# A change to a kernel

A Trainium2 kernel in Tile for eight cores. Each change is traced through the code before it is run; then its result is given, and at the end why.

## The inputs

From the reference program:

~~~python
D_MODEL = 1024
BATCH = 1
SEQ = 1024
DEPTH = 2
CHUNK = 64
N_MIXERS = 2
FOX_HEADS = 8
FOX_HEAD_DIM = D_MODEL // FOX_HEADS
Q_BLOCK = 128
RET_HEADS = 4
RET_QK_DIM = D_MODEL // RET_HEADS
RET_V_DIM = 2 * D_MODEL // RET_HEADS
D_FF = -(-8 * D_MODEL // (3 * 256)) * 256
ROPE_BASE = 10000.0
EPS = 1e-6
N_FOX_LAYERS = (DEPTH + 1) // 2
N_RET_LAYERS = DEPTH // 2
kernel_name = "fox_retnet_interleaved_trunk"
_drawn_inputs = setup_float32
def setup_float32(seed: int = 0) -> dict:
    key = jax.random.key(0)
    ks = jax.random.split(key, 12)
    f32 = jnp.float32
    x = jax.random.normal(ks[0], (BATCH, SEQ, D_MODEL), f32)
    norm_mix = 1.0 + 0.02 * jax.random.normal(ks[1], (DEPTH, D_MODEL), f32)
    norm_ffn = 1.0 + 0.02 * jax.random.normal(ks[2], (DEPTH, D_MODEL), f32)
    fox_w_in = jax.random.normal(ks[3], (N_FOX_LAYERS, D_MODEL, 3 * D_MODEL + FOX_HEADS), f32) * D_MODEL ** -0.5
    fox_b_f = 3.0 + 0.5 * jax.random.normal(ks[4], (N_FOX_LAYERS, FOX_HEADS), f32)
    fox_w_out = jax.random.normal(ks[5], (N_FOX_LAYERS, D_MODEL, D_MODEL), f32) * D_MODEL ** -0.5
    ret_w_in = jax.random.normal(ks[6], (N_RET_LAYERS, D_MODEL, 6 * D_MODEL), f32) * D_MODEL ** -0.5
    ret_w_out = jax.random.normal(ks[7], (N_RET_LAYERS, 2 * D_MODEL, D_MODEL), f32) * (2 * D_MODEL) ** -0.5
    ffn_w_in = jax.random.normal(ks[8], (DEPTH, D_MODEL, 2 * D_FF), f32) * D_MODEL ** -0.5
    ffn_w_out = jax.random.normal(ks[9], (DEPTH, D_FF, D_MODEL), f32) * D_FF ** -0.5
    final_norm = 1.0 + 0.02 * jax.random.normal(ks[10], (D_MODEL,), f32)
    return {"x": x, "norm_mix": norm_mix, "norm_ffn": norm_ffn,
            "fox_w_in": fox_w_in, "fox_b_f": fox_b_f, "fox_w_out": fox_w_out,
            "ret_w_in": ret_w_in, "ret_w_out": ret_w_out,
            "ffn_w_in": ffn_w_in, "ffn_w_out": ffn_w_out, "final_norm": final_norm}
def setup_float32(seed=0):
    import zlib
    import numpy as np
    out = dict(_drawn_inputs(seed))
    spreads = {}
    factors = {}
    for name, (base, spread) in spreads.items():
        noise = np.random.default_rng([zlib.crc32(name.encode()), seed]).standard_normal(out[name].shape)
        drawn = base * np.exp(spread * noise) if base else spread * noise
        out[name] = __import__('jax').numpy.asarray(drawn.astype(out[name].dtype))
    for name, factor in factors.items():
        out[name] = (out[name] * factor).astype(out[name].dtype)
    return out
def setup_inputs():
    return {k: jnp.asarray(v).astype(jnp.bfloat16) for k, v in setup_float32(0).items()}
~~~

## The kernel

This version passes the check below. Parts that the changes do not touch are left out, as marked.

~~~python
import contextlib
import numpy as np
import ml_dtypes
from concourse import mybir
import concourse.bass as bass
BF = mybir.dt.bfloat16
F32 = mybir.dt.float32
I32 = mybir.dt.int32
A = mybir.AluOpType
AF = mybir.ActivationFunctionType
ET = mybir.EngineType
G8 = [list(range(8))]
NCH = 4
UT = 256
NT = 2
NH = 4
HW = 256
FF = 352
def input_shard_spec():
    e = ("core_a", "core_b", "hbm")
    return {
        "fox_w_out": (None, e, None),
        "ffn_w_out": (None, e, None),
        "ret_w_out": (None, e, None),
    }
def _consts():
    b16 = ml_dtypes.bfloat16
    ident = np.eye(128, dtype=b16)
    k = np.arange(128)
    pair = np.where((k[:, None] // 64 == k[None, :] // 64) & (k[:, None] % 16 == k[None, :] % 16), 1.0 / 1024, 0.0).astype(np.float32)
    inv = 10000.0 ** (-np.arange(128, dtype=np.float32) / np.float32(128))
    ang = np.arange(1024, dtype=np.float32)[None, :] * inv.astype(np.float32)[:, None]
    cs = np.stack([np.cos(ang), np.sin(ang)], 1).astype(b16)
    lg = np.log((1.0 - 2.0 ** (-5.0 - np.arange(4))).astype(np.float32)).astype(np.float64)
    u = np.arange(1024)[None, :]
    p = np.arange(128)[:, None]
    ok = (u // 64) >= (p // 64)
    dec = np.stack([np.concatenate([np.where(ok, np.exp(l * np.abs(u - p)), 0.0)[:, :256], np.exp(l * u[:, :256]) + 0.0 * p], 1) / 16.0
                    for l in lg]).astype(b16)
    kd = np.stack([np.concatenate([np.exp(-l * (128 * np.arange(6)[None, :] + p)), np.exp(l * 256 * np.arange(4)[None, :]) + 0.0 * p], 1)
                   for l in lg]).astype(np.float32)
    cmask = np.where(np.arange(128)[None, :] <= np.arange(128)[:, None], 0.0, -1e30).astype(np.float32)
    ones2 = np.zeros((128, 2, 2), np.float32)
    ones2[:, 0, 0] = 1.0 / 512
    ones2[:, 1, 1] = 1.0 / 512
    sel = np.zeros((8, 16, 130), np.float32)
    for c in range(8):
        for r in range(8):
            if r // 2 == c // 2:
                sel[c, 2 * r, :128] = 1.0
                sel[c, 2 * r, 128] = 1.0
                sel[c, 2 * r + 1, 129] = 1.0
    hsel = np.zeros((8, 40, 128), np.float32)
    for c in range(8):
        hsel[c, c] = hsel[c, 32 + c] = 1.0
    return dict(hsel=hsel.astype(b16), ident=ident, pair=pair, cs=cs, dec=dec, kd=kd, cmask=cmask, ones2=ones2.astype(b16), sel=sel.astype(b16))
SHIFT = []
class VT:
    def __init__(s, pool, shape, dt, tag, bufs, psum=False):
        s.pool, s.shape, s.dt, s.tag, s.bufs, s.psum = pool, shape, dt, tag, bufs, psum
        s.real = None
        s.hist = []
        s.nops = 0
        s.state = 0
        s.done = 0
        s.end = 0.0
        s.idx = None
    def ap(s):
        if s.real is None and s.psum == "bank":
            n = int(np.prod(s.shape[1:]))
            b, dt = s.pool[s.tag][s.slot]
            if s.dt != dt:
                b = b.bitcast(s.dt)
            b = b[0:s.shape[0], 0:n]
            if len(s.shape) > 2:
                ax = " ".join("abcde"[:len(s.shape) - 1])
                b = b.rearrange(f"p ({ax}) -> p {ax}", **{"abcde"[i]: d for i, d in enumerate(s.shape[1:])})
            s.real = b
        if s.real is None:
            s.real = s.pool.tile(s.shape, s.dt, name="t_" + s.tag, tag=s.tag, bufs=s.bufs)
        return s.real
    def __getitem__(s, k):
        return s.ap()[k]
class Op:
    __slots__ = ("eng", "dur", "fn", "deps", "nd", "succ", "vts", "prio", "prio0", "tab", "lat", "lat0", "end", "start", "est", "on", "bus")
class Prog:
    def __init__(s):
        s.ops = []
        s.tags = {}
        s.cuts = [0]
    def cut(s):
        if s.cuts[-1] != len(s.ops):
            s.cuts.append(len(s.ops))
    def tile(s, pool, shape, dt, tag, bufs, psum=False):
        v = VT(pool, shape, dt, tag, bufs, psum)
        lst = s.tags.setdefault(tag, [])
        v.idx = len(lst)
        lst.append(v)
        return v
    def op(s, eng, dur, fn, r=(), w=(), tab=None, lat=0.0, prio=None, bus=None):
        o = Op()
        o.eng = eng if isinstance(eng, tuple) else (eng,)
        o.dur = dur if isinstance(dur, dict) else {e: dur for e in o.eng}
        o.fn, o.tab, o.lat, o.bus = fn, tab, lat, bus
        o.prio0 = len(s.ops) if prio is None else prio
        o.lat0 = lat
        deps, vts = {}, []
        for acc, wr in ((r, False), (w, True)):
            for a in acc:
                vt, key = a if isinstance(a, tuple) else (a, None)
                for (k2, o2, wr2) in vt.hist:
                    if o2 is not o and (wr or wr2) and (key is None or k2 is None or key == k2):
                        deps[id(o2)] = o2
                vt.hist.append((key, o, wr))
                if vt not in vts:
                    vts.append(vt)
                    vt.nops += 1
        o.vts = vts
        o.deps = list(deps.values())
        o.succ = []
        for d in o.deps:
            d.succ.append(o)
        o.nd = len(o.deps)
        o.end = o.start = None
        o.est = 0.0
        s.ops.append(o)
        return o
    def schedule(s, shift=()):
        stage = -1
        for i, o in enumerate(s.ops):
            if stage + 1 < len(s.cuts) and i == s.cuts[stage + 1]:
                stage += 1
            o.nd, o.est, o.lat = len(o.deps), 0.0, o.lat0
            o.prio = o.prio0 if o.prio0 < 1 else o.prio0 + (shift[stage] if stage < len(shift) else 0)
        for lst in s.tags.values():
            for v in lst:
                v.state = v.done = 0
                v.end = 0.0
        free = {}
        live = {t: 0 for t in s.tags}
        freed = {t: [] for t in s.tags}
        banks = {}
        bus = 0.0
        nxt = {t: 0 for t in s.tags}
        cur_tab = [None]
        ready = [o for o in s.ops if o.nd == 0]
        order = []
        SEM = 0.12
        def slot_time(o):
            t = 0.0
            need = {}
            for v in o.vts:
                if v.state == 0:
# ... lines 154 to 160 left out
                    if used > v.bufs:
                        t = max(t, sorted(freed[v.tag])[n - 1] + SEM)
            return t
        while len(order) < len(s.ops):
            cand = []
            for o in ready:
                st = slot_time(o)
                if st is None:
                    continue
                for e in o.eng:
                    t = max(o.est, st, free.get(e, 0.0))
                    if e == "ACT" and o.tab and cur_tab[0] != o.tab:
                        t += 1.3
                    cand.append((t, o.prio, e, o))
            if not cand:
                raise RuntimeError("schedule stuck: " + str([(o.eng, [v.tag for v in o.vts]) for o in ready][:12]))
            best = {}
            for c in cand:
                t0 = best.get(c[2])
                if t0 is None or c[0] < t0:
                    best[c[2]] = c[0]
            e = min(best, key=lambda k: best[k])
            t0 = best[e]
            t, _, e, o = min((c for c in cand if c[2] == e and c[0] <= t0 + 1e-6), key=lambda c: c[1])
            if len(o.eng) > 1:
                alts = [c for c in cand if c[3] is o]
                t, _, e, o = min(alts, key=lambda c: c[0] + o.dur[c[2]])
            if e == "ACT" and o.tab:
                cur_tab[0] = o.tab
            o.start, o.on = t, e
            o.end = t + o.dur[e]
            free[e] = o.end
            if o.bus is not None:
                hw = e == "SP"
                bus = max(bus, o.end + (0.65 if o.prio == -1 else 1.2 if hw else 0.5)) + o.bus
                o.lat = bus - o.end + (0.7 if o.prio == -1 else 1.7 if hw else 0.25)
            for v in o.vts:
                if v.state == 0:
                    v.state = 1
                    live[v.tag] += 1
                    if v.psum == "bank":
                        bk = banks.setdefault(v.tag, [(0.0, i) for i in range(v.bufs)])
                        bk.sort()
                        v.slot = bk.pop(0)[1]
                    if live[v.tag] + len(freed[v.tag]) > v.bufs:
                        freed[v.tag].remove(min(freed[v.tag]))
                    if not v.psum:
                        nxt[v.tag] += 1
                v.done += 1
                v.end = max(v.end, o.end + o.lat)
                if v.done == v.nops:
                    v.state = 2
                    if v.psum == "bank":
                        banks[v.tag].append((v.end, v.slot))
                    live[v.tag] -= 1
                    freed[v.tag].append(v.end)
            ready.remove(o)
            for q in o.succ:
                l = 0.0 if (e == "PE" and q.eng == ("PE",)) else SEM + (0.1 if e == "PE" else 0.0)
                q.est = max(q.est, o.end + o.lat + l)
                q.nd -= 1
                if q.nd == 0:
                    ready.append(q)
# ... lines 224 to 226 left out
def kernel(tc, ins, outs):
    nc = tc.nc
    V, S, T, SY, PL = nc.vector, nc.scalar, nc.tensor, nc.sync, nc.gpsimd
    C = {k: nc.inline_tensor(v, name="cst_" + k) for k, v in _consts().items()}
    x, out = ins["x"], outs[0]
    P = Prog()
    with contextlib.ExitStack() as st:
# ... lines 234 to 236 left out
        def W(shape, dt, tag):
            return P.tile(wp, shape, dt, tag, 1)
        def Z(shape, dt, tag, bufs=1):
            if tag in bank:
                return P.tile(bank, shape, dt, tag, len(bank[tag]), psum="bank")
            return P.tile(sp, shape, dt, tag, bufs)
        def PS(shape, tag, dt=F32):
            return P.tile(bank, shape, dt, tag, len(bank[tag]), psum="bank")
        bank = {t: [(pp.tile([128, 512], F32, name=f"{t}{i}")[:], F32) for i in range(n)] for t, n in (("mm", 5), ("acc", 1), ("sm", 2))}
        FX = wp.tile([128, 16384], BF, name="FX")
        at = 0
        for t, n, sz in (("sb", 3, 2048), ("P", 3, 1024), ("PT", 3, 1024), ("negc", 1, 2048), ("vt", 4, 256)):
            bank[t] = [(FX[:, at + i * sz:at + (i + 1) * sz], BF) for i in range(n)]
            at += n * sz
        after = []
        def load(vt, dst, src, mb, eff=1.0, w=None, late=False, now=None):
            if late:
                P.op("POOL", 0.06, lambda: PL.memset(late(), 0.0), r=list(after), w=[w or vt])
                P.op("SP", 0.36, lambda: SY.dma_start(out=dst(), in_=src), w=[w or vt], bus=mb / (0.33 * eff))
                return
            if now:
                S.dma_start(out=dst(), in_=src)
            P.op("SP", 0.36, (lambda: None) if now else (lambda: SY.dma_start(out=dst(), in_=src)), w=[w or vt],
                 bus=mb / (0.36 * eff), prio=-1)
        cols = lambda n: n / 960.0
        dv1 = lambda n: 0.065 + n / 960.0
        dv2 = lambda n: 0.065 + n / 1920.0
        ac = lambda n: 0.06 + n / 1200.0
        pe = lambda n: n / 1950.0
        ident = W([128, 128], BF, "ident")
        load(ident, lambda: ident[:], C["ident"][:], 0.06, now="act")
        grow = W([32, 128], BF, "grow")
        load(grow, lambda: grow[0:16, :], ins["norm_mix"].rearrange("n (d p) -> (n d) p", p=128), 0.01, w=(grow, 0), now="act")
# ... lines 270 to 279 left out
        wfox = W([128, 8, 384], BF, "wfox")
        fw = ins["fox_w_in"][0].rearrange("(k p) f -> p k f", p=128)
        def load_fox(i, **kw):
            load(wfox, (lambda i=i: wfox[:, :, i * 128:(i + 1) * 128]), fw[:, :, bass.ds(pid * 128 + i * 1024, 128)],
                 0.26, 0.5, w=(wfox, i), **kw)
# ... lines 285 to 340 left out
        def load_gfin():
            P.op("POOL", 0.06, lambda: PL.memset(gfin[:, 0:1], 0.0), r=list(after), w=[gfin])
            for t in range(NT):
                for h in range(NH):
                    P.op("SP", 0.4, (lambda t=t, h=h: SY.dma_start(
                        out=gfin[t * 64 + h * 16:t * 64 + h * 16 + 16, :],
                        in_=ins["final_norm"][h * HW:(h + 1) * HW].partition_broadcast(16))), w=[(gfin, t * 4 + h)], bus=0.03)
# ... lines 348 to 356 left out
        xres = [W([128, HW], F32, f"xres{c}") for c in range(NCH)]
        def evac(vo, fo, vi, fi, n, ro=None):
            o = P.op(("ACT", "DVE"), {"ACT": ac(n), "DVE": dv1(n)}, None, r=[vi], w=[ro or vo])
            o.fn = lambda: (S.copy if o.on == "ACT" else V.tensor_copy)(fo(), fi())
        mhalf = W([128, NCH], F32, "mhalf")
        P.op("POOL", 0.1, lambda: PL.memset(mhalf[:], -0.5), w=[mhalf])
        def scaled(vo, fo, vi, fi, vs, fs, n, dve):
            o = P.op(("ACT", "DVE"), {"ACT": ac(n) + .1, "DVE": dve}, None, r=[vi, vs], w=[vo])
            o.fn = lambda: (S.activation(fo(), fi(), AF.Copy, scale=fs()) if o.on == "ACT"
                            else V.tensor_scalar(fo(), fi(), fs(), None, A.mult))
        eps = W([128, 1], F32, "eps")
        P.op("POOL", 0.1, lambda: PL.memset(eps[:], 1e-6), w=[eps])
        def rsqrt(src, fsrc, n, floor=None, add=None, p0=0, p1=128):
            v = P.tile(sp, [128, n], F32, f"rv{n}", 8, psum=True)
            y = P.tile(sp, [128, n], F32, f"rs{n}", 8, psum=True)
            if add is not None:
                P.op("DVE", .07, lambda: V.tensor_scalar(v[p0:p1], fsrc(), add(), 1024e-6, A.add, A.add), r=[src], w=[v])
            elif floor is None:
                P.op("DVE", .07, lambda: V.tensor_scalar(v[p0:p1], fsrc(), 1e-6, None, A.add), r=[src], w=[v])
            else:
                P.op("DVE", .07, lambda: V.tensor_scalar(v[p0:p1], fsrc(), floor, 1e-6, A.max, A.add), r=[src], w=[v])
            P.op("POOL", .535, lambda: PL.tensor_tensor(y[p0:p1], v[p0:p1], mhalf[p0:p1, 0:n], A.pow), r=[v, mhalf], w=[y])
            return y
        def norm_scale(c, t=None):
            p0, p1 = (0, 128) if t is None else (t * 64, t * 64 + 64)
            sq = Z([128, HW], BF, "sq", 2)
            ss = Z([128, 1], F32, "ss", 4)
            P.op("ACT", ac(HW) + .13, lambda: S.activation(sq[p0:p1], xres[c][p0:p1], AF.Square, accum_out=ss[p0:p1]),
                 r=[(xres[c], t)], w=[sq, ss])
            ps = PS([128, 1], "sm")
            P.op("PE", .15, lambda: T.matmul(ps[p0:p1], lhsT=pair[p0:p1, p0:p1], rhs=ss[p0:p1], start=True, stop=True),
                 r=[pair, ss], w=[ps])
            return rsqrt(ps, lambda: ps[p0:p1], 1, p0=p0, p1=p1)
        hT = [W([128, 8, 8, 32], BF, f"hT{c}") for c in range(NCH)]
# ... lines 391 to 397 left out
        semi = [0]
        def send(dst, fdst, src, fsrc, bus, rk=None, wk=None, extra=(), **kw):
            k = semi[0]
            semi[0] += 1
            def fn():
                cc = ccb[0]
                inc = cc.remote_dma_broadcast_einops(fdst(), fsrc(), remote_sem=cc.sems[k], **kw)
                cc.wait_inc(cc.sems[k], inc, acquire=[fdst()])
            P.op("POOL", .1, fn, r=([src] if rk is None else [(src, k_) for k_ in rk]) + list(extra), w=[dst if wk is None else (dst, wk)], bus=bus)
        def norm_gather(c, n):
# ... lines 408 to 416 left out
            for b in range(NT):
                P.op("DVE", dv1(128), (lambda b=b: V.tensor_tensor(
                    hs[:, :, b, :].rearrange("p h (a t) -> p t h a", t=NT),
                    tp[:, b],
                    gT[:, n * 8 + b:n * 8 + 8:NT].unsqueeze(1).unsqueeze(3).to_broadcast([128, NT, NH, 16]),
                    A.mult)), r=[tp, gT], w=[(hs, b)])
            send(hT[c], lambda: hT[c][:].rearrange("p r d k -> p r (d k)"), hs,
                 lambda: hs[:].rearrange("p h b k -> p (h b k)"), 1.46, repeat="R p c -> S p R c")
        def exchange(c, snd, first=False, t=None, pe_sum=False):
# ... lines 426 to 436 left out
            if pe_sum:
                ps = PS([128, HW], "mm")
                def sm():
                    for r in range(8):
                        T.matmul(ps[p0:p1], lhsT=ident[p0:p1, p0:p1], rhs=rv_[p0:p1, r, :], start=(r == 0), stop=(r == 7))
                P.op("PE", 8 * pe(HW), sm, r=[k, ident], w=[ps])
                P.op("DVE", dv1(HW), lambda: V.tensor_add(xres[c][p0:p1], x0[1](), ps[p0:p1]), r=[ps, x0[0]], w=[(xres[c], t)])
                return
# ... lines 445 to 448 left out
        def toks(t_, t):
            return t_.rearrange("p (m t) -> p t m", t=NT)[:, t]
        def proj_out(c, stats, wouts, scale=None, snd=None, ts=range(NT)):
# ... lines 452 to 456 left out
            for t in ts:
                for h in range(2):
                    ps = PS([128, 512], "mm")
                    def mm(i0, i1, t=t, h=h, ps=ps):
                        for i in range(i0, i1):
                            T.matmul(ps[:], lhsT=stats[i][1]() if half else toks(stats[i][1](), t),
                                     rhs=wouts[i][1]()[:, h * 512:(h + 1) * 512], start=(i == 0), stop=(i == n_ - 1))
                    for i0, i1 in ([(0, n_ - 1), (n_ - 1, n_)] if n_ > 2 else [(0, n_)]):
                        P.op("PE", (i1 - i0) * pe(512), (lambda mm=mm, i0=i0, i1=i1: mm(i0, i1)),
                             r=[a for a, _ in stats[i0:i1]] + [b for b, _ in wouts[i0:i1]], w=[ps])
                    fo = lambda t=t, h=h: snd[:, t, h * 512:(h + 1) * 512]
                    if half and t == NT - 1:
                        for q, en in enumerate(("ACT", "DVE")):
                            P.op(en, .3, (lambda q=q, en=en, t=t, h=h, ps=ps: (S.copy if en == "ACT" else V.tensor_copy)(
                                snd[:, t, h * 512 + q * 256:h * 512 + q * 256 + 256], ps[:, q * 256:q * 256 + 256])),
                                r=[ps], w=[(snd, (t, h, q))])
                    elif scale is None:
                        evac(snd, fo, ps, (lambda ps=ps: ps[:]), 512, ro=(snd, t * 2 + h))
                    else:
                        o = P.op(("ACT", "DVE"), {"ACT": ac(512) + .09, "DVE": dv1(512) + .06}, None, r=[ps, scale], w=[(snd, t * 2 + h)])
                        o.fn = lambda o=o, ps=ps, t=t, fo=fo: (
                            S.activation(fo(), ps[:], AF.Copy, scale=scale[:, t:t + 1]) if o.on == "ACT"
                            else V.tensor_scalar(fo(), ps[:], scale[:, t:t + 1], None, A.mult))
            return snd
        def projT(c, w, wkey, o, n, ps, sl, t=None):
            N = UT if t is None else UT // NT
            def mm():
                for d in range(8):
                    rhs = hT[c][:, :, d, :]
                    if t is not None:
                        rhs = rhs.rearrange("p r (a t) -> p t r a", t=NT)[:, t]
                    T.matmul(ps[0:n, sl * N:(sl + 1) * N], lhsT=w[:, d, o:o + n], rhs=rhs, start=(d == 0), stop=(d == 7))
            P.op("PE", 8 * pe(N), mm, r=[hT[c], (w, wkey)], w=[ps])
        def projV(c, w, wkey, o, n, ps):
            def mm():
                for t in range(NT):
                    for d in range(8):
                        for j in range(4):
                            T.matmul(ps[32 * j:32 * j + 32, t, :], lhsT=hT[c][:, t * 4 + j, d, :], rhs=w[:, d, o:o + n],
                                     start=(d == 0), stop=(d == 7), skip_group_check=True)
            P.op("PE", 16 * pe(n) + .2, mm, r=[hT[c], (w, wkey)], w=[ps])
        qk = [W([128, 2, UT], BF, f"qk{c}") for c in range(NCH)]
        vt = [Z([128, NT, 128], BF, "vt") for c in range(NCH)]
        negc = Z([128, 1024], F32, "negc")
        negm = [W([128, NT, 128], F32, f"negm{c}") for c in range(NCH)]
        scl = 128.0 ** -0.5
        def fox(c):
            P.cut()
            c0 = c * UT
            nl = PS([128, UT], "mm")
            def nlm():
                T.matmul(nl[:], lhsT=hsel[:], rhs=fall[:, :, c, :], start=True, stop=True)
            P.op("PE", .2, nlm, r=[hsel, fall], w=[nl])
            P.op("DVE", 0.07 + 2 * cols(UT), lambda: V.tensor_tensor_scan(
                negc[:, c0:c0 + UT], ones[:, 0:UT], nl[:], 0.0 if c == 0 else negc[:, c0 - 1:c0], A.mult, A.add),
                r=[nl, ones] + ([(negc, c - 1)] if c else []), w=[(negc, c)])
            P.op("POOL", .6, lambda: PL.tensor_tensor(
                negm[c][:], negc[:, c0:c0 + UT].rearrange("p (t j) -> p t j", t=NT),
                cmask[:].unsqueeze(1).to_broadcast([128, NT, 128]), A.add), r=[(negc, c), cmask], w=[negm[c]])
            ps = PS([128, 512], "mm")
            projT(c, wfox, 0, 0, 128, ps, 0)
            projT(c, wfox, 1, 128, 128, ps, 1)
            evac(qk[c], lambda: qk[c][:].rearrange("p i t -> p (i t)"), ps, lambda ps=ps: ps[:], 512)
            pv = PS([128, 512], "mm")
            projT(c, wfox, 2, 256, 128, pv, 0)
            vT = Z([128, UT], BF, "vT", 2)
            evac(vT, lambda: vT[:], pv, lambda: pv[:, 0:UT], UT)
            tp = PS([128, NT, 128], "sm", BF)
            def tps():
                for t in range(NT):
                    T.transpose(tp[:, t, :], vT[:, t * 128:(t + 1) * 128], ident[:])
            P.op("PE", .16, tps, r=[vT, ident], w=[tp])
            evac(vt[c], lambda: vt[c][:], tp, lambda: tp[:], 256)
            oT = Z([128, UT], BF, "oT", 2)
            ops = PS([128, UT], "acc")
            for t in range(NT):
                P.cut()
                Tt = NT * c + t
                Wd = (Tt + 1) * 128
                sb = Z([128, 1024], F32, "sb", 3)
                prev = None
                for b0 in range(0, Wd, 512):
                    b1 = min(Wd, b0 + 512)
                    ps = PS([128, 512], "mm")
                    def smm(ps=ps, b0=b0, b1=b1, t=t):
                        for k0 in range(b0, b1, UT):
                            k1 = min(b1, k0 + UT)
                            T.matmul(ps[:, k0 - b0:k1 - b0], lhsT=qk[c][:, 0, t * 128:(t + 1) * 128],
                                     rhs=qk[k0 // UT][:, 1, 0:k1 - k0], start=True, stop=True)
                    P.op("PE", pe(b1 - b0), smm, r=[qk[k] for k in range(b0 // UT, (b1 - 1) // UT + 1)] + [qk[c]], w=[ps])
                    e = min(b1, Tt * 128)
                    pcs = []
                    if e > b0:
                        pcs.append((b0, e, negc, (lambda b0=b0, e=e: negc[:, b0:e])))
                    if b1 == Wd:
                        pcs.append((Tt * 128, Wd, negm[c], (lambda t=t: negm[c][:, t, :])))
                    for (s0, s1, bv, bf_) in pcs:
                        m = Z([128, 1], F32, "mx", 8)
                        rr = [ps] + ([(negc, k) for k in range(s0 // UT, (s1 - 1) // UT + 1)] if bv is negc else [bv])
                        P.op("DVE", dv1(s1 - s0) + .08, (lambda s0=s0, s1=s1, ps=ps, b0=b0, bf_=bf_, prev=prev, m=m, sb=sb:
                             V.tensor_tensor_reduce(sb[:, s0:s1], ps[:, s0 - b0:s1 - b0], bf_(), 1.0,
                                                    -3.0e38 if prev is None else prev[:], A.add, A.max, m[:])),
                             r=rr + ([prev] if prev else []), w=[(sb, s0), m])
                        prev = m
# ... lines 561 to 564 left out
                P.op("ACT", ac(Wd) + .22, (lambda Pm=Pm, sb=sb, nm=nm, rs=rs, Wd=Wd: S.activation(
                    Pm[:, 0:Wd], sb[:, 0:Wd], AF.Exp, bias=nm[:], scale=scl, accum_out=rs[:])), r=[sb, nm], w=[Pm, rs], tab="ln")
                rl = Z([128, 1], F32, "rl", 4)
                P.op("DVE", .08, (lambda rl=rl, rs=rs: V.reciprocal(rl[:], rs[:])), r=[rs], w=[rl])
                dg = Z([128, 128], BF, "dg", 3)
                scaled(dg, lambda dg=dg: dg[:], ident, lambda: ident[:], rl, lambda rl=rl: rl[:], 128, .16)
                PT = Z([128, 8, 128], BF, "PT", 3)
                for j0 in range(0, Tt + 1, 4):
                    j1 = min(Tt + 1, j0 + 4)
                    ps = PS([128, 512], "mm")
                    def pmm(ps=ps, j0=j0, j1=j1, Pm=Pm, dg=dg):
                        for j in range(j0, j1):
                            T.matmul(ps[:, (j - j0) * 128:(j - j0 + 1) * 128], lhsT=Pm[:, j * 128:(j + 1) * 128],
                                     rhs=dg[:], start=True, stop=True)
                    P.op("PE", pe((j1 - j0) * 128), pmm, r=[Pm, dg], w=[ps])
                    evac(PT, (lambda PT=PT, j0=j0, j1=j1: PT[:, j0:j1, :].rearrange("p j i -> p (j i)")), ps,
                         (lambda ps=ps, j0=j0, j1=j1: ps[:, 0:(j1 - j0) * 128]), (j1 - j0) * 128, ro=(PT, j0))
                def av(PT=PT, Tt=Tt, t=t):
                    for j in range(Tt + 1):
                        T.matmul(ops[:, t * 128:(t + 1) * 128], lhsT=vt[j // NT][:, j % NT, :], rhs=PT[:, j, :],
                                 start=(j == 0), stop=(j == Tt))
                P.op("PE", pe(Wd), av, r=[PT] + vt[0:c + 1], w=[ops])
            evac(oT, lambda: oT[:], ops, lambda: ops[:], UT)
            return proj_out(c, [(oT, lambda: oT[:])], [(wfo, lambda: wfo[:])])
        tail = {}
        def ffn(l, c, t=None):
            P.cut()
            wi, wo = wfi[l], wff[l]
            N = UT if t is None else UT // NT
            av = Z([128, 3, N], BF, "av", 2)
            pg, pu = PS([128, 512], "mm"), PS([128, 512], "mm")
            for i in range(2):
                projT(c, wi, 0, i * 128, 128, pg, i, t)
            for i in range(2):
                projT(c, wi, 1, 256 + i * 128, 128, pu, i, t)
            sg = Z([128, 512], BF, "sg", 3)
            P.op("ACT", ac(2 * N), lambda: S.activation(sg[:, 0:2 * N], pg[:, 0:2 * N], AF.Silu), r=[pg], w=[sg], tab="silu")
            P.op("DVE", dv1(2 * N), lambda: V.tensor_tensor(
                av[:, 0:2, :].rearrange("p i t -> p (i t)"), pu[:, 0:2 * N], sg[:, 0:2 * N], A.mult), r=[pu, sg], w=[(av, 0)])
            pc = PS([128, 512], "mm")
            H = N // 2
            projT(c, wi, None, 512, 128, pc, 0, t)
            def half():
                for d in range(8):
                    for q in range(2):
                        rhs = hT[c][:, 4 * q:4 * q + 4, d, :]
                        if t is not None:
                            rhs = rhs.rearrange("p r (a t) -> p t r a", t=NT)[:, t]
                        T.matmul(pc[q * 64:q * 64 + 64, N:N + H], lhsT=wi[:, d, 640:704], rhs=rhs, start=False, stop=(d == 7),
                                 skip_group_check=True)
# ... lines 615 to 651 left out
        def ret(c):
# ... lines 653 to 662 left out
            def smm():
                for jj in range(NT):
                    for i in range(2):
                        T.matmul(ps[:, jj, jj * 128:UT], lhsT=rk[c][:, i, jj * 128:(jj + 1) * 128], rhs=rq[c][:, i, jj * 128:UT],
                                 start=(i == 0), stop=(i == 1))
# ... lines 668 to 677 left out
                def crm():
                    for k in range(2):
                        for i in range(2):
                            T.matmul(ya[:, i, :], lhsT=stS[:, k, i * 128:(i + 1) * 128], rhs=qd[:, k, :],
                                     start=(k == 0 and i == 0), stop=False, skip_group_check=True)
                P.op("PE", 4 * pe(UT), crm, r=[stS, qd], w=[ya])
            def avm():
                for jj in range(NT):
                    for i in range(2):
                        T.matmul(ya[:, i, jj * 128:UT], lhsT=rv[c][:, jj, i * 128:(i + 1) * 128], rhs=pt[:, jj, jj * 128:UT],
                                 start=(c == 0 and jj == 0 and i == 0), stop=(jj == NT - 1), skip_group_check=True)
# ... lines 689 to 694 left out
            if c < NCH - 1:
                ktp = PS([128, NT, 2, 128], "sm", BF)
                def kts():
                    for jj in range(NT):
                        for i in range(2):
                            T.transpose(ktp[:, jj, i, :], rk[c][:, i, jj * 128:(jj + 1) * 128], ident[:])
                P.op("PE", .265, kts, r=[rk[c], ident], w=[ktp])
                kt = Z([128, NT, 256], BF, "kt", 2)
                for jj in range(NT):
# ... lines 704 to 708 left out
                if c == 0:
                    ret_state["ps"] = PS([128, 2, 256], "mm")
                sps_ = ret_state["ps"]
                def stu():
                    for jj in range(NT):
                        for i in range(2):
                            T.matmul(sps_[:, i, :], lhsT=kt[:, jj, i * 128:(i + 1) * 128], rhs=rv[c][:, jj, :],
                                     start=(c == 0 and jj == 0 and i == 0), stop=(jj == NT - 1), skip_group_check=True)
                P.op("PE", 4 * pe(256), stu, r=[kt, rv[c]], w=[sps_])
                stS_ = ret_state["sb"] = Z([128, 2, 256], BF, "stS", 2)
                o2 = P.op(("ACT", "DVE"), {"ACT": ac(512) + .09, "DVE": dv1(512) + .06}, None, r=[sps_, kd], w=[stS_])
# ... lines 720 to 722 left out
            for i, yy in enumerate((y, y2)):
                P.op("DVE", dv2(UT), (lambda i=i, yy=yy: V.tensor_add(ys[i][:], yy[:, 0, :], yy[:, 1, :])), r=[yy], w=[ys[i]])
            sps = PS([2, UT], "sm")
            def stm():
                for i in range(2):
                    T.matmul(sps[:], lhsT=ones2[:, i, :], rhs=ys[i][:], start=(i == 0), stop=(i == 1))
            P.op("PE", .335, stm, r=ys + [ones2], w=[sps])
            hl = Z([2, 2, UT], BF, "hl", 2)
            P.op("ACT", ac(UT), lambda: S.copy(hl[:, 0, :], sps[:]), r=[sps], w=[(hl, 0)])
# ... lines 732 to 734 left out
            P.cut()
            pg = PS([128, 512], "mm")
            for i in range(2):
                projT(c, wret, 2, 512 + i * 128, 128, pg, i)
            sg = Z([128, 512], BF, "sg", 3)
            P.op("ACT", ac(512), lambda: S.activation(sg[:], pg[:], AF.Silu), r=[pg], w=[sg], tab="silu")
            mu = PS([128, UT], "mm")
            def mum():
                for k in range(2):
                    T.matmul(mu[:], lhsT=sel[:, 0:128], rhs=stt[:, k * UT:(k + 1) * UT], start=(k == 0), stop=(k == 1))
            P.op("PE", .335, mum, r=[sel, stt], w=[mu])
            z = Z([128, 2, UT], BF, "z", 2)
            P.op("DVE", dv1(512), lambda: V.tensor_tensor(z[:], y[:], mu[:].unsqueeze(1).to_broadcast([128, 2, UT]), A.subtract),
                 r=[y, mu], w=[z])
            P.op("DVE", dv2(512), lambda: V.tensor_mul(z[:], z[:], sg[:].rearrange("p (i t) -> p i t", i=2)), r=[z, sg], w=[z])
            sp2 = PS([128, NT, 2], "sm")
            def s2m():
                for t in range(NT):
                    for k in range(2):
                        T.matmul(sp2[:, t, :], lhsT=toks(stt[:, k * UT:(k + 1) * UT], t), rhs=sel[:, 128:130],
                                 start=(k == 0), stop=(k == 1))
            P.op("PE", .11, s2m, r=[sel, stt], w=[sp2])
            ms = Z([128, NT, 2], F32, "ms", 2)
            P.op("DVE", .07, lambda: V.tensor_copy(ms[:], sp2[:]), r=[sp2], w=[ms])
            mq = Z([128, NT], F32, "mq", 2)
            P.op("DVE", .07, lambda: V.tensor_mul(mq[:], ms[:, :, 0], ms[:, :, 0]), r=[ms], w=[mq])
            vr = Z([128, NT], F32, "vr", 2)
            P.op("DVE", .07, lambda: V.tensor_sub(vr[:], ms[:, :, 1], mq[:]), r=[ms, mq], w=[vr])
            rstd = rsqrt(vr, lambda: vr[:], NT, 0.0)
            return proj_out(c, [(z, lambda: z[:, 0, :]), (z, lambda: z[:, 1, :])],
                            [(wro, lambda: wro[:, 0, :]), (wro, lambda: wro[:, 1, :])], scale=rstd)
        def warm(n, after=()):
            wps = PS([128, 128], "acc")
            def fn():
                for _ in range(n):
                    T.matmul(wps[:], lhsT=ident[:], rhs=ident[:], start=True, stop=True)
            P.op("PE", n * (.066 if n == 4 else .107), fn, r=[ident] + list(after), w=[wps])
        for _ in range(5):
            warm(6)
        ss = Z([128, 2], F32, "ss4")
        sqb = Z([128, 1024], BF, "P", 3)
        P.op("ACT", ac(512) + .1, lambda: S.activation(sqb[:, 0:512], xown[:, 0:512], AF.Square, accum_out=ss[:, 0:1]),
             r=[xown], w=[(sqb, 0), (ss, 0)])
        P.op("DVE", dv1(512) + .1, lambda: V.tensor_tensor_reduce(
            sqb[:, 512:1024], xown[:, 512:1024], xown[:, 512:1024], 1.0, 1024e-6, A.mult, A.add, ss[:, 1:2]),
            r=[xown], w=[(sqb, 1), (ss, 1)])
        rstd0 = Z([128, 1], F32, "rstd0")
        P.op("ACT", .15, lambda: S.activation(rstd0[:], ss[:, 0:1], AF.Sqrt, bias=ss[:, 1:2]), r=[ss], w=[rstd0])
        P.op("ACT", 0.0, lambda: S.preload_act_table_set("natural_log_exp_and_others"), r=[rstd0], tab="ln")
        P.op("DVE", .08, lambda: V.reciprocal(rstd0[:], rstd0[:]), r=[rstd0], w=[rstd0])
        xn0 = Z([128, 1024], BF, "P", 3)
        tp0 = PS([128, 8, 128], "mm", BF)
        for q in range(2):
            P.op("DVE", dv2(512), (lambda q=q: V.tensor_scalar(
                xn0[:, q * 512:q * 512 + 512], xown[:, q * 512:q * 512 + 512], rstd0[:], 32.0, A.mult, A.mult)), r=[xown, rstd0], w=[(xn0, q)])
            def tps0(q=q):
                for d in range(4 * q, 4 * q + 4):
                    T.transpose(tp0[:, d, :], xn0[:, d * 128:(d + 1) * 128], ident[:])
            P.op("PE", .45, tps0, r=[(xn0, q), ident], w=[(tp0, q)])
        warm(18, [tp0])
        hs0 = Z([128, NCH, 8, 32], BF, "PT", 3)
        def send0(c, after=()):
            send(hT[c], lambda: hT[c][:].rearrange("p r d k -> p r (d k)"), hs0,
                 lambda: hs0[:, c].rearrange("p d k -> p (d k)"), 1.46, rk=[c], extra=after, repeat="R p c -> S p R c")
        for c in range(NCH):
            for q0, q1 in [(0, 4), (4, 8)] if c == 0 else [(0, 8)]:
                P.op("DVE", dv1(32 * (q1 - q0)), (lambda c=c, q0=q0, q1=q1: V.tensor_tensor(
                    hs0[:, c, q0:q1], tp0[:, q0:q1, c * 32:(c + 1) * 32], gT[:, q0:q1].unsqueeze(2).to_broadcast([128, q1 - q0, 32]), A.mult)),
                    r=[(tp0, q0 // 4) if c == 0 else tp0, gT], w=[(hs0, c)])
            if c < 2:
                send0(c)
            if c == 1:
                after[:] = [(hs0, 1)]
                load(cmask, lambda: cmask[:], C["cmask"][:], 0.06, late=lambda: cmask[:, 0:1])
        P.op("DVE", 0.07, lambda: V.tensor_copy(bff[:], bfr[:]), r=[bfr, hs0], w=[bff])
        FT = NCH * 32
        fps = PS([8, FT], "sm")
        def fmm():
            for d in range(8):
                T.matmul(fps[:], lhsT=wf8[:, d, :], rhs=hs0[:, :, d, :], start=(d == 0), stop=(d == 7))
        P.op("PE", .6, fmm, r=[hs0, wf8], w=[fps])
        warm(14, [fps])
        ab, mn, nlf = [Z([8, FT], F32, t_) for t_ in ("ab", "mn", "nl")]
        P.op("ACT", ac(FT), lambda: S.activation(ab[:], fps[:], AF.Abs, bias=bff[:]), r=[fps, bff], w=[ab])
        P.op("DVE", dv1(FT), lambda: V.tensor_scalar(mn[:], fps[:], bff[:], 0.0, A.add, A.min), r=[fps, bff], w=[mn])
        P.op("ACT", ac(FT), lambda: S.activation(ab[:], ab[:], AF.Exp, scale=-1.0), r=[ab], w=[ab], tab="ln")
        P.op("ACT", ac(FT), lambda: S.activation(ab[:], ab[:], AF.Ln, bias=1.0), r=[ab], w=[ab], tab="ln")
        P.op("DVE", dv1(FT), lambda: V.tensor_sub(nlf[:], ab[:], mn[:]), r=[ab, mn], w=[nlf])
        fhl = Z([40, FT], BF, "fhl")
# ... lines 824 to 835 left out
        def last_setup(c):
            for k, p in enumerate((0, 64)):
                P.op("POOL", .3, (lambda p=p: PL.tensor_copy(
                    pair2[p:p + 64].rearrange("p (u m) -> p u m", u=2),
                    pair[p:p + 64, p:p + 64].unsqueeze(1).to_broadcast([64, 2, 64]))), r=[pair], w=[(pair2, k)])
                P.op("DVE", .2, (lambda k=k, p=p: V.tensor_copy(gfin2[p:p + 64], gfin[64:128, k * 128:k * 128 + 128])),
                     r=[gfin], w=[(gfin2, k)])
            P.op("ACT", ac(HW), lambda: S.copy(xhl[:, 0], xres[c][:]), r=[xres[c]], w=[(xhl, 0)])
            P.op("DVE", dv1(HW), lambda: V.tensor_sub(xhl[:, 1], xres[c][:], xhl[:, 0]), r=[xres[c], (xhl, 0)], w=[(xhl, 1)])
        def last_exchange(c, t, snd):
            p0, p1 = t * 64, t * 64 + 64
            rv_ = recv_all[c]
            send(rv_, lambda: rv_[p0:p1], snd, lambda: snd[:, t], .73, rk=[(t, h, q) for h in range(2) for q in range(2)] if t else [0, 1], wk=t,
                 rearrange="R (S a) (h f) -> S (h a) R f", sizes=dict(a=16, h=NH))
        def last_finish(c, t, done):
            p0, p1 = t * 64, t * 64 + 64
            rv_ = recv_all[c]
            xs = PS([128, 128], "mm")
            def add(n, src, first, last):
                for k in range(n):
                    for u in range(2):
                        T.matmul(xs[u * 64:u * 64 + 64], lhsT=ident[p0:p1, p0:p1], rhs=src(k)[:, u * 128:u * 128 + 128],
                                 start=(first and k == 0), stop=(last and k == n - 1), skip_group_check=True)
            P.op("PE", .25, lambda: add(2, lambda k: xhl[p0:p1, k], True, False), r=[xhl, ident], w=[xs])
            P.op("PE", .6, lambda: add(8, lambda k: rv_[p0:p1, k], False, True), r=[(rv_, t), ident, (done, 2)], w=[xs])
            sq = Z([128, HW], BF, "sq", 2)
            ss = Z([128, 1], F32, "ss", 4)
            P.op("ACT", ac(128) + .13, lambda: S.activation(sq[:, 0:128], xs[:], AF.Square, accum_out=ss[:]), r=[xs], w=[sq, ss])
            xg = Z([128, 128], F32, "xgl", 2)
            P.op("DVE", dv1(128), lambda: V.tensor_tensor(xg[:], xs[:], gfin2[:], A.mult), r=[xs, gfin2], w=[xg])
            ps = PS([128, 1], "sm")
            P.op("PE", .1, lambda: T.matmul(ps[:], lhsT=pair2[:], rhs=ss[:], start=True, stop=True), r=[pair2, ss], w=[ps] if t else [ps, (done, 2)])
            y = P.tile(sp, [128, 1], F32, "rs1", 8, psum=True)
# ... lines 869 to 888 left out
        def finish(c, t=None, after=(), late=None):
# ... lines 890 to 903 left out
            if late is not None:
                late.append(lambda snd: P.op("ACT", .1, lambda: S.dma_start(out=od, in_=ob), r=[(obs[c], t)] + snd))
                return
            P.op("SP", .36, lambda: SY.dma_start(out=od, in_=ob), r=[(obs[c], t)], bus=1.6 if t is None else .8)
        after[:] = [fhl]
        load(pair, lambda: pair[:], C["pair"][:], 0.06, late=lambda: pair[:, 0:1])
# ... lines 910 to 912 left out
        for t in range(NT):
            for h in range(NH):
                P.op("SP", 0.4, (lambda t=t, h=h: SY.dma_start(
                    out=xin[t * 64 + h * 16:t * 64 + h * 16 + 16],
                    in_=xr[bass.ds(pid, 1), t, h].rearrange("o a c f -> (o a) c f"))), w=[(xin, t * 4 + h)], bus=0.1)
        for layer in range(2):
            for c in range(NCH):
# ... lines 920 to 929 left out
            for c in range(NCH):
# ... lines 931 to 936 left out
                elif c == NCH - 1:
# ... lines 938 to 941 left out
                    exchange(c - 1, prev)
                    finish(c - 1, late=late)
                    snd0, snd = [f() for f in outs_]
                    pieces = [(snd, (1, h, q)) for h in range(2) for q in range(2)]
                    P.op("ACT", 1.28, lambda: S.preload_act_table_set("sqrt_and_others"), r=[(snd0, 0)], prio=0)
                    last_exchange(c, 0, snd0)
                    last_exchange(c, 1, snd)
                    for f in late:
                        f(pieces)
                    done = Z([1], BF, "done")
                    store0 = last_finish(c, 0, done)
                    last_finish(c, 1, done)
                    store0()
                    for _ in range(3):
                        warm(4, [snd])
        order = P.schedule(SHIFT)
        print("estimated end", max(o.end for o in order))
        tot = 0
        for tg, lst in P.tags.items():
            if lst[0].psum != "bank":
                b = max(int(np.prod(v.shape[1:])) * (2 if v.dt == BF else 4) for v in lst) * lst[0].bufs
                tot += b
        print("SBUF", tot)
        print("sends", " ".join(f"{o.start + 8.8:.2f}>{o.end + o.lat + 8.8:.2f}" for o in order if o.bus and o.eng == ("POOL",)))
        print("loads", " ".join(f"{o.start + 8.8:.2f}>{o.end + o.lat + 8.8:.2f}" for o in order if o.bus and o.eng == ("SP",)))
        S.preload_act_table_set("sqrt_and_others")
        for o in order:
            if o.prio == -1:
                o.fn()
        for v in shared:
            v.ap()
        with tc.manual_schedule(engines={ET.PE, ET.DVE, ET.Activation, ET.Pool}):
            with tc.collective(replica_groups=G8, sems=semi[0], shared_outs=[
                    v[:].rearrange("p r d k -> p r (d k)") if v in hT else
                    v[:].rearrange("h r c t -> h r (c t)") if v is fall else v[:] for v in shared] + [FX[:]]) as cc:
                ccb.append(cc)
                for o in order:
                    if o.prio != -1:
                        o.fn()
~~~

## The check

Each version is built for the chip and then run in the instruction-level simulator with its race detector on. The run must end, and the outputs must be finite and agree with the reference within bounds. A version can fail by a data race, a semaphore race, a deadlock, NaN or inf, wrong values, a read of memory that it has not written, or a refusal by the build. The simulator fills memory that was never written with NaN and refuses most reads of bytes that still belong to an earlier tile. Tile gives a tile its slot at its first write; tiles of one tag take their slots in the order in which the code first writes them, while other ready work may be reordered; a deadlock over slots is found when the kernel is built.

## Change 1, to the kernel above

~~~diff
--- before.py
+++ after.py
@@ -54,7 +54,7 @@
     for c in range(8):
         hsel[c, c] = hsel[c, 32 + c] = 1.0
     return dict(hsel=hsel.astype(b16), ident=ident, pair=pair, cs=cs, dec=dec, kd=kd, cmask=cmask, ones2=ones2.astype(b16), sel=sel.astype(b16))
-SHIFT = []
+SHIFT = [-39, -18, -31, -20, -57, 99, -68, 37, -106, -68, 82, 5, 33, 1, -42, 18, -51, 46, -81, 80, -164, 17, 11, -4, 0, -89, 0, 84, 69, -14, -41, 38, -62, -17, -8, -16, -33, 48, 57, -50, 47, -26, 10, -34, -69, 15, 16, -10, 53, -9, 0, -94, -3, -29, -21, 75, -12, -63, -60, 0, 71, -47, 0, 35, 60, -52, 0, -27, -57, 25, 57, 81, -115, -107, 5, -16, -101, 0, 81, 110, 109, -76, 55, 71, 104]
 class VT:
     def __init__(s, pool, shape, dt, tag, bufs, psum=False):
         s.pool, s.shape, s.dt, s.tag, s.bufs, s.psum = pool, shape, dt, tag, bufs, psum
@@ -192,8 +192,8 @@
             free[e] = o.end
             if o.bus is not None:
                 hw = e == "SP"
-                bus = max(bus, o.end + (0.65 if o.prio == -1 else 1.2 if hw else 0.5)) + o.bus
-                o.lat = bus - o.end + (0.7 if o.prio == -1 else 1.7 if hw else 0.25)
+                bus = max(bus, o.end + (0.65 if o.prio0 == -1 else 1.2 if hw else 0.5)) + o.bus
+                o.lat = bus - o.end + (0.7 if o.prio0 == -1 else 1.7 if hw else 0.25)
             for v in o.vts:
                 if v.state == 0:
                     v.state = 1
@@ -494,7 +494,7 @@
                         for j in range(4):
                             T.matmul(ps[32 * j:32 * j + 32, t, :], lhsT=hT[c][:, t * 4 + j, d, :], rhs=w[:, d, o:o + n],
                                      start=(d == 0), stop=(d == 7), skip_group_check=True)
-            P.op("PE", 16 * pe(n) + .2, mm, r=[hT[c], (w, wkey)], w=[ps])
+            P.op("PE", 16 * pe(n) + .11, mm, r=[hT[c], (w, wkey)], w=[ps])
         qk = [W([128, 2, UT], BF, f"qk{c}") for c in range(NCH)]
         vt = [Z([128, NT, 128], BF, "vt") for c in range(NCH)]
         negc = Z([128, 1024], F32, "negc")
@@ -517,16 +517,9 @@
             projT(c, wfox, 0, 0, 128, ps, 0)
             projT(c, wfox, 1, 128, 128, ps, 1)
             evac(qk[c], lambda: qk[c][:].rearrange("p i t -> p (i t)"), ps, lambda ps=ps: ps[:], 512)
-            pv = PS([128, 512], "mm")
-            projT(c, wfox, 2, 256, 128, pv, 0)
-            vT = Z([128, UT], BF, "vT", 2)
-            evac(vT, lambda: vT[:], pv, lambda: pv[:, 0:UT], UT)
-            tp = PS([128, NT, 128], "sm", BF)
-            def tps():
-                for t in range(NT):
-                    T.transpose(tp[:, t, :], vT[:, t * 128:(t + 1) * 128], ident[:])
-            P.op("PE", .16, tps, r=[vT, ident], w=[tp])
-            evac(vt[c], lambda: vt[c][:], tp, lambda: tp[:], 256)
+            pv = PS([128, NT, 128], "mm")
+            projV(c, wfox, 2, 256, 128, pv)
+            evac(vt[c], lambda: vt[c][:], pv, lambda: pv[:], 256)
             oT = Z([128, UT], BF, "oT", 2)
             ops = PS([128, UT], "acc")
             for t in range(NT):
@@ -779,8 +772,9 @@
             sqb[:, 512:1024], xown[:, 512:1024], xown[:, 512:1024], 1.0, 1024e-6, A.mult, A.add, ss[:, 1:2]),
             r=[xown], w=[(sqb, 1), (ss, 1)])
         rstd0 = Z([128, 1], F32, "rstd0")
-        P.op("ACT", .15, lambda: S.activation(rstd0[:], ss[:, 0:1], AF.Sqrt, bias=ss[:, 1:2]), r=[ss], w=[rstd0])
-        P.op("ACT", 0.0, lambda: S.preload_act_table_set("natural_log_exp_and_others"), r=[rstd0], tab="ln")
+        lnset = Z([1], F32, "lnset")
+        P.op("ACT", .15, lambda: S.activation(rstd0[:], ss[:, 0:1], AF.Sqrt, bias=ss[:, 1:2]), r=[ss], w=[rstd0, lnset])
+        P.op("ACT", 0.0, lambda: S.preload_act_table_set("natural_log_exp_and_others"), r=[lnset], tab="ln")
         P.op("DVE", .08, lambda: V.reciprocal(rstd0[:], rstd0[:]), r=[rstd0], w=[rstd0])
         xn0 = Z([128, 1024], BF, "P", 3)
         tp0 = PS([128, 8, 128], "mm", BF)
@@ -966,7 +960,7 @@
         print("loads", " ".join(f"{o.start + 8.8:.2f}>{o.end + o.lat + 8.8:.2f}" for o in order if o.bus and o.eng == ("SP",)))
         S.preload_act_table_set("sqrt_and_others")
         for o in order:
-            if o.prio == -1:
+            if o.prio0 == -1:
                 o.fn()
         for v in shared:
             v.ap()
@@ -976,5 +970,5 @@
                     v[:].rearrange("h r c t -> h r (c t)") if v is fall else v[:] for v in shared] + [FX[:]]) as cc:
                 ccb.append(cc)
                 for o in order:
-                    if o.prio != -1:
+                    if o.prio0 != -1:
                         o.fn()
~~~

### Trace

1. The diff, hunk by hunk.
 - `SHIFT` goes from empty to a list of per-stage priority offsets; it touches only `o.prio` in `schedule`, and so the emission order, the bank slots and the engine chosen for an op that may run on ACT or DVE.
 - The bus model tests `o.prio0 == -1` in place of `o.prio`.
 - `projV` cost becomes `16 * pe(n) + .11`; a modelled time only.
 - `fox`: `pv` becomes an `mm` tile of [128, NT, 128], filled by `projV`; `vT` (pool `sp`), `tp` (tag `sm`), the two transposes and one evacuation go.
 - A dummy `lnset` tile of shape [1] carries the order from the Sqrt to the table preload.
 - The two emission loops test `prio0`.

2. Shift arithmetic. `o.prio = o.prio0 if o.prio0 < 1 else o.prio0 + (shift[stage] ...)`. Early loads (-1) and the explicit `prio=0` preload stay put. In stage 0, an op with `prio0` 38 and shift -39 gets priority -1. Would that op be taken for an early load? Under the old test it would have been emitted before `manual_schedule`, and skipped afterwards. The new tests in the bus model and in both loops use `prio0`, so the op with `prio0` 38 is emitted in order, once. A list shorter or longer than the cuts is harmless: `stage < len(shift)` gives 0 beyond it, and surplus entries are never indexed.

3. Can the shifts reverse a dependence? An op enters `ready` only when `q.nd` reaches 0, and `nd` is restored as `len(o.deps)`. Priority chooses only among ready ops. So what remains is whether some printed pair relied on creation order without a `hist` entry. Checks:
 - `negc`: the scan for c=2 reads `(negc, 1)` and writes `(negc, 2)`; the score ops list every key they read.
 - `ops`: both `av` ops write the same unkeyed tile, so t=0 ends before t=1 starts. The second start clears bits, not the finished columns.
 - `sps_`: each `stu` writes it and each evacuation reads it, so c=0, 1, 2 stay in order.
 - `last_finish`: the start op and the finishing op both write `xs`; `done` orders t=1's finishing op after t=0's `pair2` matmul.
 - Late loads: memset and DMA both write the target; readers made later depend on both. `gfin` uses key None for the memset, which conflicts with all eight piece keys.
 None of these is open to a reversal.

4. Bank slots under the new order. On first touch `bk.pop(0)` takes a slot, and it returns to `banks` only when `v.done == v.nops`, that is, after every user has been placed in the order. Reuse is therefore always later in emission, and the views alias real tiles on which Tile orders the accesses. Could the greedy walk get stuck with all five `mm` banks live? The slot test is partly left out and the walk cannot be run here in full; `ret_state["ps"]` holds one bank for a while, as before. `fox` used to want an `mm` and an `sm` tile for v and now wants one `mm` tile, so the change asks for fewer banks, not more. No printed line shows a cycle.

5. Cross-core writes. `send` writes peers' `hT[c]`. Could an early peer overwrite `hT[c]` while this core still reads it for v? The new reader is the `projV` op, whose chain is `pv` → `vt[c]` → `av` → `ops` → `oT` → `snd` of this core. A peer refills `hT[c]` only after combining parts from all cores, so this core's part must have left, and that follows the read by data. The rest of `exchange` and `norm_gather` is left out. Each send has its own `cc.sems[k]`, fixed at creation, so reordered sends do not share a count.

6. `projV` in `fox`, by hand. Call: `projV(c, wfox, 2, 256, 128, pv)`. For t=0, d=0: j=0 writes `pv[0:32, 0, :]` from `hT[c][:, 0, 0, :]` (128 × 32) and `wfox[:, 0, 256:384]`; j=1 writes partitions 32–63 from r=1; j=3 writes 96–127. Middle trip t=0, d=4: start is False, so it adds. Last trip t=1, d=7, j=3: partitions 96–127, column block 1, r=7, stop True.
 Suspicion: four groups are open in one bank. The Trainium skill's PSUM page says a start clears bits over the bank times the quadrants written, and that groups in different quadrants are independent. Each j is one quadrant exactly. At t=1, d=0 the start clears bits of block 0 as well, but block 0 took its last add at t=0, d=7, and data is kept. All 128 partitions × 256 columns get written, so the evacuation reads no unwritten word.

7. Two TensorE tiles in one bank: the outputs start at 0/32/64/96, so they are column tiles; contraction is the full 128 rows, so no second row tile exists. The skill's PSUM page permits different column tiles in one bank on disjoint partitions. Output is fp32; bf16 operands are as elsewhere.

8. Does the layout of `vt` stay the same? Before: `vT` columns run over (r, k) as r*32+k; the transpose of columns t*128…t*128+127 puts r = 4t + j, k on partition 32j + k. Now partition 32j + k of block t comes from r = 4t + j. These agree, e.g. column 200 is r=6, k=8: t=1, j=2, partition 72 in both. The feature axis is w columns 256–383 in both. Rounding to bf16 also happens once in both.

9. Shapes: `PS([128, NT, 128], "mm")` takes 256 of 512 fp32 columns and rearranges them to `p a b`; `evac` copies [128, 2, 128] fp32 into `vt[c]`, 256 bf16 values, slot size 256. ACT and DVE may both read PSUM. `lambda: pv[:]` closes over this call's `pv`, which is not rebound. The dependence on `(wfox, 2)` is kept through `(w, wkey)`. `projV` is defined above `fox`.

10. Removed names: `vT` and `tp` have no remaining use in the printed part of `fox`; part of it is left out. The consumer `av` lists `vt[0:c + 1]`, so it waits on the new evacuation.

11. `lnset`. Nothing calls `ap()` on it, so no memory is allotted or read; its two accesses, a write by Sqrt and a read by the preload, still force Sqrt first. `done` has the same shape [1]; in the size print `np.prod(())` is 1, giving 4 bytes. What was dropped is the edge from the preload to `V.reciprocal(rstd0...)`. The preload touches no bytes of `rstd0`, and the reciprocal still follows Sqrt through `rstd0`. Could an `ln` function run ahead of Sqrt and leave the wrong table? Abs, Exp and Ln need `fps`, which needs `hs0`, `tp0`, `xn0` and finally `rstd0`. That chain forbids it.

12. Later table sets: shifts may move a Silu across the closing sqrt preload. The skill's ScalarE page says a back-end pass puts a load before each activation needing one, so that would cost time, not values.

13. Weighing. No printed line yields a certain fault. The riskiest new access is the four-quadrant accumulation into one `mm` bank of `pv`, closed by the t-outermost loop with `start=(d == 0)` on separate 32-partition quadrants. The riskiest remainder is a reordered pair inside the left-out lines, or a stuck greedy walk; neither is shown. The forecast is a pass.

Verdict before the run: it passes the check (chance of passing: 87 in 100).

### Result

The version passed the check.

## Why change 1 passed

A near version read memory that it had not written, or went out of bounds:

~~~text
concourse.bass_interp.WorkerFailure: Worker process crashed during simulation: 1 (exit code 1), 2 (exit code 1), 3 (exit code 1), 5 (exit code 1), 7 (exit code 1)
Worker 1 raised RuntimeError: Attempt to read data for psum tensor mm0_103 (id: 1) accessed memory that's uninitialized
(The other workers' errors are in this exception's `raised`, and on stderr.)
~~~

From that version to this one:

~~~diff
--- before.py
+++ after.py
@@ -193,6 +193,6 @@
             if o.bus is not None:
                 hw = e == "SP"
-                bus = max(bus, o.end + (0.65 if o.prio == -1 else 1.2 if hw else 0.5)) + o.bus
-                o.lat = bus - o.end + (0.7 if o.prio == -1 else 1.7 if hw else 0.25)
+                bus = max(bus, o.end + (0.65 if o.prio0 == -1 else 1.2 if hw else 0.5)) + o.bus
+                o.lat = bus - o.end + (0.7 if o.prio0 == -1 else 1.7 if hw else 0.25)
             for v in o.vts:
                 if v.state == 0:
@@ -961,5 +961,5 @@
         S.preload_act_table_set("sqrt_and_others")
         for o in order:
-            if o.prio == -1:
+            if o.prio0 == -1:
                 o.fn()
         for v in shared:
@@ -971,4 +971,4 @@
                 ccb.append(cc)
                 for o in order:
-                    if o.prio != -1:
+                    if o.prio0 != -1:
                         o.fn()
~~~

The riskiest place is the collision between the new offsets and the value -1, which marks early loads. `o.prio = o.prio0 if o.prio0 < 1 else o.prio0 + (shift[stage] if stage < len(shift) else 0)` lets an ordinary op reach -1: in stage 0, an op with `prio0` 38 and shift -39 would do so, and other stages might. The rule is in the code: the first loop runs every marked op before `manual_schedule`, and the second skips it.

With `if o.prio0 == -1:` and `if o.prio0 != -1:`, the mark is the creation-time value, which in the printed code only `load` sets to -1, so each compute op is emitted once, at its place in `order`.

The near version differs only in testing `o.prio`. A shifted op equal to -1 is then pulled out of dependency order, ahead of its producers. Its run stopped with "psum tensor mm0_103 (id: 1) accessed memory that's uninitialized": a read of bytes of an `mm` bank that nothing had yet written. The two tests differ only for an op whose shifted value is -1, so at least one op collided. Likely the displaced op is an evacuation or another reader of that bank; the message does not name the op, and which `prio0` collides cannot be counted with lines left out. Under the empty `SHIFT`, `o.prio` equalled `o.prio0`, which protected the old tests.

On a chip. No chip run of this version is shown, and a pass in the simulator leaves that open.

The trace in hindsight. Step 2 decided it: it derived the -1 collision and closed it with `prio0`; the near run confirms that mechanism. Step 4 left the greedy walk open because part of `slot_time` is left out, and step 5 left `exchange` and `norm_gather` unread; the pass settles both doubts for the simulator. Step 12 leaned on the back end's table loads. Step 13 named the four-quadrant accumulation in `pv` as the riskiest access; that is sound by steps 6 and 7, but the near run shows step 2's place was the one that broke.

To carry over. When a change starts shifting a priority that also serves as a marker value, check that every test of the marker, in cost model and emission loops alike, reads the unshifted field.
